# A change to a kernel

A Trainium2 kernel in Tile. Each change is traced through the code before it is run; then its result is given, and at the end why.

## The inputs

From the reference program:

~~~python
D_MODEL = 1024
BATCH = 1
SEQ = 128
DEPTH = 2
DEC_BATCH = 1
DEC_SEQ = 512
PAST_LEN = 128
N_GROUPS = 4
GROUP_W = D_MODEL // N_GROUPS
HEAD_DIM = 64
CONV_CH = GROUP_W
CONV_WIDTH = 3
SGU_W = GROUP_W
SGU_HEADS = SGU_W // HEAD_DIM
CHUNK = 128
MLA_HEADS = 4
MLA_NOPE = 64
MLA_ROPE = 32
MLA_V = GROUP_W // MLA_HEADS
MLA_Q_LORA = D_MODEL // 4
MLA_KV_LORA = D_MODEL // 8
SWA_HEADS = GROUP_W // HEAD_DIM
SWA_KV_HEADS = 2
SWA_GROUP = SWA_HEADS // SWA_KV_HEADS
SWA_WINDOW = 128
SWA_BLOCK = 128
Q_BLOCK = 128
MLP_HIDDEN = 4 * D_MODEL
GRID_W = 64
ROPE_THETA = 10000.0
EPS = 1e-6
N_MOD = 6
IN_COLS = 3 * CONV_CH + 2 * SGU_W + MLA_Q_LORA + MLA_KV_LORA + MLA_ROPE + (SWA_HEADS + 2 * SWA_KV_HEADS) * HEAD_DIM
MLA_SCALE = (MLA_NOPE + MLA_ROPE) ** -0.5
SWA_SCALE = HEAD_DIM ** -0.5
NEG_INF = -1e30
kernel_name = 'hybrid_flow_prefix_step'
~~~

The reference program's inputs, by name, type and shape:

~~~text
x_prompt: float32 [1, 128, 1024]
x_sample: float32 [1, 512, 1024]
cache_mla_ckv: float32 [1, 2, 128, 128]
cache_mla_kpe: float32 [1, 2, 128, 32]
cache_swa_k: float32 [1, 2, 128, 2, 64]
cache_swa_v: float32 [1, 2, 128, 2, 64]
c: float32 [1, 1024]
c_ctx: float32 [1024]
w_ada: float32 [2, 1024, 6144]
b_ada: float32 [2, 6144]
norm1: float32 [2, 1024]
norm2: float32 [2, 1024]
w_in: float32 [2, 1024, 2208]
conv_w: float32 [2, 3, 256]
sgu_norm: float32 [2, 256]
sgu_w: float32 [2, 4, 128, 128]
sgu_b: float32 [2, 4, 128]
mla_q_norm: float32 [2, 256]
mla_w_q_up: float32 [2, 256, 384]
mla_kv_norm: float32 [2, 128]
mla_w_kv_up: float32 [2, 128, 512]
swa_sink: float32 [2, 4]
w_out: float32 [2, 1024, 1024]
mlp_w1: float32 [2, 1024, 4096]
mlp_w2: float32 [2, 4096, 1024]
final_norm: float32 [1024]
~~~

## The kernel

This version passes the check below. Parts that the changes do not touch are left out, as marked.

~~~python
from contextlib import ExitStack
import numpy as np
import concourse.bass as bass
import concourse.tile as tile
from concourse import mybir
from concourse._compat import with_exitstack
from concourse.masks import make_identity
F32 = mybir.dt.float32
F32R = mybir.dt.float32r
BF16 = mybir.dt.bfloat16
AF = mybir.ActivationFunctionType
ALU = mybir.AluOpType
AX = mybir.AxisListType
PSUM = bass.MemoryType.PSUM
D = 1024
KT = 8
LAT = 512
CTX = 128
TOK = LAT + CTX
DEPTH = 2
HID = 4096
EPS = 1e-6
MLA_SCALE = 96 ** -0.5
SWA_SCALE = 0.125
GELU_C = 0.044715
K_FIRST = (0, 1, 2, 3, 6, 7, 4, 5)
K_PAIRS = (0, 4, 1, 5, 2, 6, 3, 7)
NB = 4
C1 = ((1, 1),)
C2 = ((1, 1, 0), (1, 0, 0))
GELU_S = float(np.sqrt(2.0 / np.pi))
HALVES = ((0, 384), (384, 256))
HT = TOK // 2
REGIONS = (((0, 384, 0),), ((384, 128, 0), (512, 128, 1)))
U_SQ, U_SK, U_AC, U_AX, U_AB = 0, 2, 3, 5, 7
U_W1 = 9
U_W2 = 41
N_UNITS = 73
V_BADA, V_N1, V_N2, V_QN, V_CW, V_SB, V_END = 0, 48, 56, 64, 66, 72, 76
R_KV, R_SG, R_SINK, R_END = 0, 128, 384, 388
@with_exitstack
def step_kernel(ctx, tc, xT, wf, wt, wt3, wo1, wo2, wq, wkvs, wada, wnat, wnat2, vec, rows, fnorm, cvec, cache, kpec,
                masks, rope_s, rope_q, rope_k, o_y, o_ckv, o_kpe, o_k, o_v):
    nc = tc.nc
    const = ctx.enter_context(tc.tile_pool(name="const", bufs=1))
    pool_a = ctx.enter_context(tc.tile_pool(name="pa", bufs=12))
    pool_b = ctx.enter_context(tc.tile_pool(name="pb", bufs=6))
    pool_p = ctx.enter_context(tc.tile_pool(name="pp", bufs=5))
    rawp = ctx.enter_context(tc.tile_pool(name="raw", bufs=3))
    hlp = ctx.enter_context(tc.tile_pool(name="hl", bufs=4))
    t2 = ctx.enter_context(tc.tile_pool(name="t2", bufs=3))
    sm = ctx.enter_context(tc.tile_pool(name="sm", bufs=2))
    mm = ctx.enter_context(tc.tile_pool(name="mm", bufs=2, space=PSUM))
    fl = ctx.enter_context(tc.tile_pool(name="fl", bufs=2, space=PSUM))
    s2 = ctx.enter_context(tc.tile_pool(name="s2", bufs=2, space=PSUM))
    phase = {}
    def open_phase(name, **pools):
        phase["stack"] = ExitStack()
        for key, bufs in pools.items():
            phase[key] = phase["stack"].enter_context(
                tc.tile_pool(name=f"{key}_{name}", bufs=bufs, reuse_waits="tile"))
    def close_phase():
        phase.pop("stack").close()
    uid = [0]
    def nm(s):
        uid[0] += 1
        return f"{s}_{uid[0]}"
    turn = [0]
    def bank(s="bk", which=None):
        if which is None:
            which = turn[0]
            turn[0] ^= 1
        return (mm, fl)[which].tile([128, 512], F32, tag=("mm", "fl")[which], name=nm(s))
    def bank2(s="bk2"):
        return s2.tile([128, 2, 512], F32, tag="s2", name=nm(s))
    def ta(shape, s, dt=F32R):
        return pool_a.tile(shape, dt, tag="a", name=nm(s))
    def tb(shape, s, dt=F32R):
        return pool_b.tile(shape, dt, tag="b", name=nm(s))
    def tp(shape, s):
        return pool_p.tile(shape, F32, tag="p", name=nm(s))
    def tt(shape, s, dt=F32R):
        return phase["pt"].tile(shape, dt, tag="t", name=nm(s))
    def pair():
        return [ta([128, 2, TOK], "y") for _ in range(2)]
    def tmp2(shape, s):
        return t2.tile(shape, F32, tag="t2", name=nm(s))
    def f(ap):
        return ap.bitcast(F32)
    x = const.tile([128, KT, TOK], F32, name="x")
    cb = const.tile([128, 2, D], F32, name="cb")
    cs = const.tile([128, 2, KT], F32, name="cs")
    nc.sync.dma_start(out=cs, in_=cvec)
    vecs = []
    for l in range(DEPTH):
        vecs.append(const.tile([128, V_END], F32, name=f"vec{l}"))
# ... lines 97 to 99 left out
    ident = const.tile([128, 128], F32, name="ident")
    make_identity(nc, ident)
    ones = const.tile([128, 1], F32, name="ones")
    nc.vector.memset(ones, 1.0)
    mhalf = const.tile([128, 8], F32, name="mhalf")
    nc.gpsimd.memset(mhalf, -0.5)
    fn = const.tile([128, KT], F32, name="fn")
    def late_consts():
        nc.sync.dma_start(out=vecs[1], in_=vec[1])
        nc.sync.dma_start(out=fn, in_=fnorm)
    ce = const.tile([128, 2, KT], F32, name="ce")
# ... lines 111 to 114 left out
    def broadcast_c():
        for g in range(2):
            for j in range(2):
                ps = bank("cb")
                for i in range(4):
                    k = 4 * j + i
                    nc.tensor.matmul(ps[:, 128 * i:128 * (i + 1)], lhsT=cs[:, g, k:k + 1].to_broadcast([128, 128]),
                                     rhs=ident, start=True, stop=True)
                nc.scalar.copy(cb[:, g, 512 * j:512 * (j + 1)], ps)
    modt = [const.tile([128, 2, 48], F32, name=f"mod{l}") for l in range(DEPTH)]
    mods = [[modt[l][:, g, :] for g in range(2)] for l in range(DEPTH)]
    gains = [[[const.tile([128, KT], F32, name=f"gain{l}{g}{n}") for n in range(2)] for g in range(2)]
             for l in range(DEPTH)]
    def ada_tile(l, ct, pool=None):
        raw = pool([128, D], "adaw", F32) if pool else rawp.tile([128, D], F32, tag="raw", name=nm("adaw"))
        nc.sync.dma_start(out=raw, in_=wada[l, ct])
        junk = bank2("junk").rearrange("p a b -> p (a b)")
        for g in range(2):
            nc.vector.tensor_tensor_reduce(
                out=raw if g else junk, in0=raw, in1=cb[:, g, :], op0=ALU.mult, op1=ALU.add, scale=1.0,
                scalar=vecs[l][:, V_BADA + ct:V_BADA + ct + 1], accum_out=mods[l][g][:, ct:ct + 1])
        v, k = divmod(ct, KT)
        if v in (1, 4):
            gain(l, v // 4, k, 1)
    def gain(l, n, k, w):
        base, c0 = (V_N1, V_N2)[n], (KT, 4 * KT)[n] + k
        for g in range(2):
            nc.vector.scalar_tensor_tensor(
                out=gains[l][g][n][:, k:k + w], in0=mods[l][g][:, c0:c0 + w], scalar=1.0,
                in1=vecs[l][:, base + k:base + k + w], op0=ALU.add, op1=ALU.mult)
    class AdaRows:
        def __init__(self, k0, nk):
            self.k0, self.nk = k0, nk
            self.ps = bank2("adar") if nk == 4 else bank("adar").rearrange("p (v n) -> p v n", v=2)
        def step(self, k, raw):
            w = 128 * self.nk
            for v in range(2):
                nc.tensor.matmul(self.ps[0:2, v, :], lhsT=cs[:, :, k], rhs=raw[:, w * v:w * v + w],
                                 start=(k == 0 and (v == 0 or self.nk == 4)),
                                 stop=(k == KT - 1 and (v == 1 or self.nk == 4)))
        def finish(self):
            k0, nk = self.k0, self.nk
            r = ta([128, 2, 128 * nk], "adas", F32)
            nc.scalar.copy(r[0:2], self.ps[0:2])
            pt = bank("adat")
# ... lines 160 to 165 left out
                nc.vector.tensor_tensor(
                    out=modt[0][:, :, c0:c0 + nk].rearrange("p g k -> p k g"),
                    in0=pt[:, 2 * nk * v:2 * nk * (v + 1)].rearrange("p (k g) -> p k g", g=2),
                    in1=vecs[0][:, V_BADA + c0:V_BADA + c0 + nk].unsqueeze(2).to_broadcast([128, nk, 2]), op=ALU.add)
            gain(0, 0, k0, nk)
    def ada_stream():
        for v in range(2, 6):
            for k in range(KT):
                yield 0, v * KT + k
        for v in (0, 1, 3, 4, 5, 2):
            for k in range(KT):
                yield 1, v * KT + k
    ada_it = ada_stream()
    def ada_steps(n, pool=None):
        for _ in range(n):
            t = next(ada_it, None)
            if t is not None:
                ada_tile(*t, pool)
    def load_unit(src, n=1024, pool=False):
        raw = rawp.tile([128, 1024], F32, tag="raw", name=nm("raw"))
        nc.sync.dma_start(out=raw[:, :n], in_=src)
        hl = hlp.tile([128, 2, 1024], F32R, tag="hl", name=nm("hl"))
        nc.scalar.copy(hl[:, 0, :n], raw[:, :n])
        (nc.gpsimd if pool else nc.vector).tensor_sub(hl[:, 1, :n], raw[:, :n], f(hl[:, 0, :n]))
        return hl
    def transpose(out, src):
        nc.tensor.transpose(out, src, ident)
    def mm3(out, lhs, rhs, start, stop, more=False):
        nc.tensor.matmul(out, lhsT=lhs[0], rhs=rhs[0], start=start, stop=False, skip_group_check=more)
        nc.tensor.matmul(out, lhsT=lhs[0], rhs=rhs[1], start=False, stop=False, skip_group_check=more)
        nc.tensor.matmul(out, lhsT=lhs[1], rhs=rhs[0], start=False, stop=stop, skip_group_check=more)
    def split(h_out, l_out, src):
        nc.scalar.copy(h_out, src)
        nc.vector.tensor_sub(l_out, src, f(h_out))
    class Norm:
        def __init__(self):
            self.rb = None
            self.s = tp([128, TOK], "ss")
        def add(self, k, t0, n, pool=False):
            if k == 0:
                nc.scalar.activation(self.s[:, t0:t0 + n], x[:, k, t0:t0 + n], AF.Square)
                return
            sq = tmp2([128, 384], "sq")
            nc.scalar.activation(sq[:, :n], x[:, k, t0:t0 + n], AF.Square)
            (nc.gpsimd if pool else nc.vector).tensor_add(self.s[:, t0:t0 + n], self.s[:, t0:t0 + n], sq[:, :n])
        def start(self):
            for k in range(KT):
                for t0, n in HALVES:
                    self.add(k, t0, n)
            self.rb = tp([128, TOK], "rbs")
            for half in range(2):
                rb = self.rstd(half)
                t0, n = HALVES[half]
                nc.scalar.copy(self.rb[:, t0:t0 + n], rb[:, :n])
        def rstd(self, half):
            t0, n = HALVES[half]
            nt = n // 128
            two = bank2("rb")
            rb, ps = two[:, 0, :], two[:, 1, :]
            for i in range(nt):
                nc.tensor.matmul(ps[:, i:i + 1], lhsT=self.s[:, t0 + 128 * i:t0 + 128 * (i + 1)],
                                 rhs=ones, start=True, stop=True)
            st = sm.tile([128, 2, 4], F32, tag="nst", name=nm("nst"))
# ... lines 229 to 236 left out
    def first_modulate():
# ... lines 238 to 242 left out
        for k in range(KT):
            raw = (tb if k % 2 == 0 or k >= 6 else tt)([128, D], "adan", F32)
            nc.sync.dma_start(out=raw, in_=wnat[k])
            ar.step(k, raw)
        ts = [None] * KT
        for i in range(3):
            two = ta([128, 2, TOK], "xr", F32)
            ts[2 * i], ts[2 * i + 1] = two[:, 0, :], two[:, 1, :]
        ts[6], ts[7] = tp([128, TOK], "xr"), tp([128, TOK], "xr")
        for k in range(KT):
            nc.vector.tensor_mul(ts[k], x[:, k, :], norm.rb)
        ar.finish()
        for k in (6, 7):
            ada_tile(0, k, tb)
            ada_tile(0, KT + k, tb)
        ar = AdaRows(4, 2)
        for k in range(0, KT, 2):
            raw = tb([128, 2, 512], "adan", F32)
            nc.sync.dma_start(out=raw, in_=wnat2[:, k:k + 2, :])
            for i in range(2):
# ... lines 263 to 271 left out
        late_consts()
        return h
    class Modulate:
        def __init__(self, norm, l, which):
            self.norm, self.l, self.which, self.sh = norm, l, which, (0, 24)[which]
            self.h, self.rb = [None] * KT, [None] * 2
            self.hf = None
        def step(self, half, k):
            if half == 0:
                self.h[k] = ta([128, 2, TOK], "h")
            if k == 0:
                self.rb[half] = self.norm.rstd(half)
            b0 = HALVES[half][0]
            t = tmp2([128, 384], "mt")
            for t0, n, g in REGIONS[half]:
                o = t0 - b0
                nc.vector.scalar_tensor_tensor(
                    out=t[:, o:o + n], in0=x[:, k, t0:t0 + n], scalar=gains[self.l][g][self.which][:, k:k + 1],
                    in1=self.rb[half][:, o:o + n], op0=ALU.mult, op1=ALU.mult)
            for t0, n, g in REGIONS[half]:
                o = t0 - b0
                shift = mods[self.l][g][:, self.sh + k:self.sh + k + 1]
                hh = self.h[k][:, 0, t0:t0 + n]
                nc.scalar.activation(hh, t[:, o:o + n], AF.Identity, bias=shift)
                if self.hf is not None and self.hf[k % 4] is not None:
                    nc.scalar.activation(self.hf[k % 4][:, k // 4, t0:t0 + n], t[:, o:o + n], AF.Identity,
                                         bias=shift)
                nc.vector.scalar_tensor_tensor(
                    out=self.h[k][:, 1, t0:t0 + n], in0=t[:, o:o + n], scalar=shift,
                    in1=f(hh), op0=ALU.add, op1=ALU.subtract)
    class Final:
        def __init__(self, norm):
            self.norm, self.rb, self.h = norm, [None] * 2, None
        def step(self, half, k):
            t0, n = HALVES[half]
            if k == 0:
                self.rb[half] = self.norm.rstd(half)
            if k % 2 == 0:
                self.y = ta([128, 2, 384], "yo", F32)
            nc.vector.scalar_tensor_tensor(out=self.y[:, k % 2, :n], in0=x[:, k, t0:t0 + n], scalar=fn[:, k:k + 1],
                                           in1=self.rb[half][:, :n], op0=ALU.mult, op1=ALU.mult)
            if k % 2:
                (nc.sync if k % 4 == 1 else nc.scalar).dma_start(out=o_y[:, k - 1:k + 1, t0:t0 + n],
                                                                 in_=self.y[:, :, :n])
    class Blocks(Modulate):
        def keep(self):
            self.hf = [cb.rearrange("p a b -> p (a b)")[:, :2 * TOK].rearrange("p (a b) -> p a b", a=2)
                       if self.l == DEPTH - 1 else None]
            self.hf += [tb([128, 2, TOK], "hf", F32) for _ in range(3)]
        def keep_rest(self):
            if self.hf[0] is None:
                self.hf[0] = phase["me"].tile([128, 2, TOK], F32, tag="s", bufs=2, name=nm("hf"))
                n = HALVES[0][1]
                for z in range(2):
                    nc.vector.tensor_add(self.hf[0][:, z, :n], f(self.h[4 * z][:, 0, :n]), f(self.h[4 * z][:, 1, :n]))
        def sums(self, s):
            if s == 0:
                self.op = {k: [None] * 4 for k in ("b11", "b21", "b22", "t1", "t2", "t3", "t4")}
            op = self.op
            if s % 2 == 0:
                t3 = phase["me"].tile([128, 2, 2, HT], F32R, tag="t3", bufs=1, name=nm("t3")) if s else \
                    tb([128, 2, 2, HT], "t3")
                for k, two in (("t2", ta([128, 2, 2, HT], "t2")), ("t3", t3), ("t1", ta([128, 2, 2, HT], "t1"))):
                    op[k][s], op[k][s + 1] = two[:, 0], two[:, 1]
            h1, h2 = self.h[s], self.h[4 + s]
            op["b11"][s], op["b21"][s], op["b22"][s] = h1[:, :, :HT], h2[:, :, :HT], h2[:, :, HT:]
            op["t4"][s] = h1[:, :, HT:]
            fx = self.hf[s]
            b11, b12, b21, b22 = fx[:, 0, :HT], fx[:, 0, HT:], fx[:, 1, :HT], fx[:, 1, HT:]
            t3, t2_ = tmp2([128, HT], "t3"), tmp2([128, HT], "t2")
            nc.vector.tensor_sub(t3, b12, b22)
            nc.vector.tensor_sub(b12, b11, b12)
            nc.vector.tensor_add(t2_, b22, b12)
            nc.vector.tensor_sub(b21, b21, t2_)
            for k, src in (("t2", t2_), ("t3", t3), ("t1", b12), ("t4", b21)):
                split(op[k][s][:, 0, :], op[k][s][:, 1, :], src)
    def act(h, k, t0, n):
        return h[k][:, 0, t0:t0 + n], h[k][:, 1, t0:t0 + n]
    def gate_add(ps, m, half, l, gate, norm):
        b0 = HALVES[half][0]
        for t0, n, g in REGIONS[half]:
            nc.vector.scalar_tensor_tensor(
                out=x[:, m, t0:t0 + n], in0=ps[:, t0 - b0:t0 - b0 + n],
                scalar=mods[l][g][:, gate + m:gate + m + 1], in1=x[:, m, t0:t0 + n],
                op0=ALU.mult, op1=ALU.add)
        if norm is not None:
            norm.add(m, *HALVES[half], m < 6)
    def layer(l, h, next_norm, nxt):
        vl = vecs[l]
        lay = phase["lay"]
        wide = tt([128, 768], "wide", F32)
        nc.sync.dma_start(out=wide, in_=masks)
        msk = lay.tile([128, 768], BF16, tag="msk", name=nm("msk"))
        nc.vector.tensor_copy(msk, wide)
        rq = lay.tile([128, TOK], F32, tag="rq", name=nm("rq"))
        nc.sync.dma_start(out=rq, in_=rope_q)
        row = lay.tile([128, R_END], F32, tag="row", name=nm("row"))
        nc.sync.dma_start(out=row, in_=rows[l].partition_broadcast(128))
        nsink = lay.tile([128, 4], F32, tag="nsink", name=nm("nsink"))
        nc.vector.tensor_scalar_mul(nsink, row[:, R_SINK:R_SINK + 4], -1.0)
        sink = row[:, R_SINK:R_SINK + 4]
        def tm_block(srcs, kn, cols, evac):
            seq = (0, 1, 3, 2) if l == 0 else (0, 1, 2, 3)
            us = {i: load_unit(srcs[i], kn * cols, l == 0) for i in seq}
            ks = [i * kn + k for i in seq for k in range(kn)]
            if l == 0:
                ada_steps(4, tt)
            for tiles in ((0, 1, 2), (3, 4)):
                if len(tiles) == 3:
                    pss = {t: bank("tm") for t in tiles}
                else:
                    two = bank2("tm")
                    pss = {t: two[:, i, :] for i, t in enumerate(tiles)}
                for i in seq:
                    u = us[i]
                    for t in tiles:
                        for k in range(kn):
# ... lines 389 to 394 left out
        st = lay.tile([128, 3, 8], F32, tag="st", name=nm("st"))
        rstd = lay.tile([128, 3, 8], F32, tag="rstd", name=nm("rstd"))
        def tm_rstd(kind, tiles, width, pre=1.0):
            a, b = tiles[0], tiles[-1] + 1
            nc.vector.tensor_scalar(out=st[:, kind, a:b], in0=st[:, kind, a:b], scalar1=pre / width,
                                    scalar2=EPS, op0=ALU.mult, op1=ALU.add)
            nc.gpsimd.tensor_tensor(out=rstd[:, kind, a:b], in0=st[:, kind, a:b], in1=mhalf[:, a:b], op=ALU.pow)
        def sumsq(kind, t, src):
            junk = tmp2([128, 256], "junk")
            nc.scalar.activation(junk[:, :src.shape[-1]], src, AF.Square, accum_out=st[:, kind, t:t + 1])
# ... lines 405 to 435 left out
        def gelu2(out, ps):
            a = tmp2([128, 256], "ga")
            nc.scalar.activation(a, ps, AF.Square)
            nc.vector.scalar_tensor_tensor(out=a, in0=a, scalar=1.0 / GELU_C, in1=ps, op0=ALU.add, op1=ALU.mult)
            nc.scalar.activation(a, a, AF.Tanh, scale=GELU_S * GELU_C)
            nc.vector.scalar_tensor_tensor(out=out, in0=a, scalar=1.0, in1=ps, op0=ALU.add, op1=ALU.mult)
        def evac_u(t, ps):
# ... lines 443 to 452 left out
            if t == 4:
                nc.sync.dma_start(out=o_ckv[l], in_=ckv[:, 4, :])
        kw = tb([128, 2, TOK], "kw")
        vw = tb([128, 5, 2, 2, 64], "vw")
        vctx = lay.tile([128, 128], F32, tag="vctx", name=nm("vctx"))
        slot_of = (0, 1, 3, 4)
# ... lines 459 to 479 left out
        tm_block([wt3[l, i] for i in range(4)], 2, 288, evac_q)
        ws = load_unit(wkvs[l, :, 512:1024], 512)
        wsH, wsL = (ws[:, s, 0:512].rearrange("p (h q) -> p h q", h=4) for s in range(2))
        for hd in range(4):
# ... lines 484 to 487 left out
            nc.vector.scalar_tensor_tensor(
                out=u_t[:, :, d0:d0 + 64], in0=ps[:, :320].rearrange("p (t d) -> p t d", t=5),
                scalar=vl[:, V_SB + hd:V_SB + hd + 1], in1=u_t[:, :, d0:d0 + 64],
                op0=ALU.add, op1=ALU.mult)
        fillers = [wf[l, U_SK], wf[l, U_SQ], wf[l, U_SQ + 1]]
        fillers += [wf[l, un + c] for c in range(2) for un in (U_AC, U_AX, U_AB)] + [wo1[l, m] for m in range(8)]
        loaded = []
        def next_unit():
            while fillers and len(loaded) < 2:
                src = fillers.pop(0)
                loaded.append(load_unit(src, src.shape[-1]))
            return loaded.pop(0)
        def fm_tile():
            u = next_unit()
            out = []
            for t0, n in HALVES:
                ps = bank("fm", 1)
                for k in range(KT):
                    mm3(ps[:, :n], (u[:, 0, 128 * k:128 * (k + 1)], u[:, 1, 128 * k:128 * (k + 1)]),
                        act(h, k, t0, n), k == 0, k == KT - 1)
                out.append(ps)
                if t0 == 0:
                    yield
            ada_steps(1)
            return out
        def run(gen):
            for _ in gen:
                pass
        rs = tt([128, 2, LAT], "rs", F32)
        nc.sync.dma_start(out=rs, in_=rope_s)
        cc = tp([128, 2, 128], "cc")
        nc.sync.dma_start(out=cc, in_=cache[l, :, 1:3, :])
        qw = [tb([128, 2, TOK], "qw") for _ in range(2)]
        xc = lay.tile([128, 3, 128], F32, tag="xc", name=nm("xc"))
        split(kw[:, 0, 256:384], kw[:, 1, 256:384], cc[:, 0, :])
        split(vw[:, 2, :, 0, :], vw[:, 2, :, 1, :], cc[:, 1, :].rearrange("p (n d) -> p n d", n=2))
        def qk(i):
            pss = yield from fm_tile()
            raw, tmp = tp([128, LAT], "fr"), tp([128, LAT], "ft")
            sc = -SWA_SCALE if i < 2 else 1.0
            nc.scalar.activation(raw[:, 0:384], pss[0][:, 0:384], AF.Copy, scale=sc)
# ... lines 529 to 542 left out
        def sgu_fm():
            for c in range(2):
                for t0, n in HALVES:
                    ps = bank("sgut", 1)
                    for i in range(n // 128):
                        transpose(ps[:, 128 * i:128 * (i + 1)], u_t[:, t0 // 128 + i, 128 * c:128 * (c + 1)])
                    yield
                    nc.scalar.activation(y_sgu[c][:, 0, t0:t0 + n], ps[:, :n], AF.Copy, scale=0.5)
                    nc.vector.scalar_tensor_tensor(
                        out=y_sgu[c][:, 1, t0:t0 + n], in0=ps[:, :n], scalar=0.5,
                        in1=f(y_sgu[c][:, 0, t0:t0 + n]), op0=ALU.mult, op1=ALU.subtract)
        y_conv = pair()
        cbuf = [None] * 4
        def conv_c(c):
            pc = yield from fm_tile()
            t, y = tt([128, TOK], "ct", F32), tp([128, TOK], "cy")
            cbuf[2 * c], cbuf[2 * c + 1] = t, y
            for (t0, n), ps in zip(HALVES, pc):
                nc.scalar.copy(t[:, t0:t0 + n], ps[:, :n])
        def conv_x(c):
            t, y = cbuf[2 * c], cbuf[2 * c + 1]
            px = yield from fm_tile()
            for (t0, n), ps in zip(HALVES, px):
                nc.vector.tensor_mul(t[:, t0:t0 + n], t[:, t0:t0 + n], ps[:, :n])
            w = vl[:, V_CW + 3 * c:V_CW + 3 * c + 3]
            nc.scalar.activation(y, t, AF.Copy, scale=w[:, 1:2])
            for a, b in ((0, LAT), (LAT, TOK)):
                nc.vector.scalar_tensor_tensor(out=y[:, a + 1:b], in0=t[:, a:b - 1], scalar=w[:, 0:1],
                                               in1=y[:, a + 1:b], op0=ALU.mult, op1=ALU.add)
                nc.vector.scalar_tensor_tensor(out=y[:, a:b - 1], in0=t[:, a + 1:b], scalar=w[:, 2:3],
                                               in1=y[:, a:b - 1], op0=ALU.mult, op1=ALU.add)
        def conv_b(c):
            y = cbuf[2 * c + 1]
            pb = yield from fm_tile()
            for (t0, n), ps in zip(HALVES, pb):
                nc.vector.tensor_mul(y[:, t0:t0 + n], y[:, t0:t0 + n], ps[:, :n])
            split(y_conv[c][:, 0, :], y_conv[c][:, 1, :], y)
        y_swa = pair()
        RNG = ((0, 3), (0, 4), (1, 4), (2, 3))
        MSK = (384, 128, 128, 0)
        ORDER = ((0, 1, 2, 3), (2, 3, 4, 1))
        def finish(pv, dst, kt, r0, q0, n):
            yt = tmp2([128, 256], "yt")
            r = slice(r0, r0 + 64)
            nc.scalar.copy(yt[0:64, :n], pv[64:128, :n])
            nc.vector.tensor_add(yt[r, :n], pv[0:64, :n], yt[0:64, :n])
            split(dst[kt][r, 0, q0:q0 + n], dst[kt][r, 1, q0:q0 + n], yt[r, :n])
        PS, PTS = {}, {}
        def swa_front(i):
# ... lines 592 to 594 left out
            S = bank2("S")
            P = PS[i] = [tp([128, 512], "P") for _ in range(2)]
            a = sm.tile([128, 4, 2], F32, tag="as", name=nm("as"))
# ... lines 598 to 617 left out
        def swa_back(i):
            hq, hf = divmod(i, 2)
            n, g = divmod(hq, 2)
            P = PS.pop(i)
            PT = [tt([128, 2, 2, 256], "PT") for _ in range(2)]
# ... lines 623 to 645 left out
        def ctx_softmax(S, P, snk):
            a = sm.tile([128, 4, 4], F32, tag="ac", name=nm("ac"))
# ... lines 648 to 665 left out
        def ctx_transpose(P):
            ps = bank("ptc", 0)
            for i in range(4):
                transpose(ps[:, 128 * i:128 * i + 128], P[:, i, :])
            nc.scalar.copy(P.rearrange("p a b -> p (a b)"), ps)
        def swa_ctx_front():
            S2 = bank2("sc")
            S = [S2[:, i // 2, 128 * (i % 2):128 * (i % 2) + 128] for i in range(4)]
            for hq in range(4):
                n, g = divmod(hq, 2)
                r = slice(64 * n, 64 * n + 64)
                nc.tensor.matmul(S[hq], lhsT=xc[r, g, :], rhs=xc[r, 2, :], start=True, stop=True)
            P = PS["ctx"] = tt([128, 4, 128], "pc", F32)
            ctx_softmax(S, P, True)
            yield
        def swa_ctx_back():
            P = PS.pop("ctx")
            ctx_transpose(P)
            yield
            pv = bank("pvc", 0).rearrange("p (n q) -> p n q", n=4)
            for hq in range(4):
                n, g = divmod(hq, 2)
                nc.tensor.matmul(pv[64 * g:64 * g + 64, n, :], lhsT=vctx[:, 64 * n:64 * n + 64],
                                 rhs=P[:, hq, :], start=True, stop=True)
            for n in range(2):
                split(y_swa[n][:, 0, LAT:], y_swa[n][:, 1, LAT:], pv[:, n, :])
        def out_tile(m, half, parts, nrm):
            t0, n = HALVES[half]
            ps = bank("out", 1)
            for i, (k, u, c0) in enumerate(parts):
                mm3(ps[:, :n], (u[:, 0, c0:c0 + 128], u[:, 1, c0:c0 + 128]), act(ys, k, t0, n),
                    i == 0, i == len(parts) - 1)
            gate_add(ps, m, half, l, 16, nrm)
        def parts1(u):
            return [(k, u, 128 * k) for k in range(6)]
        def out1(m):
            parts = parts1(next_unit())
            out_tile(m, 0, parts, None)
            if m < NB:
                yield
                out_tile(m, 1, parts, None)
            if l == 0 and m < 7:
                ada_steps(1)
        up = {}
        cqT = [ta([128, 2, TOK], "cqT") for _ in range(2)]
        def mla_cq():
            for c in range(2):
                for t0, n in HALVES:
                    ps = bank("cqt", 0)
                    for i in range(n // 128):
                        transpose(ps[:, 128 * i:128 * (i + 1)], cq[:, t0 // 128 + i, 128 * c:128 * (c + 1)])
                    g = vl[:, V_QN + c:V_QN + c + 1]
                    nc.scalar.activation(cqT[c][:, 0, t0:t0 + n], ps[:, :n], AF.Copy, scale=g)
                    nc.vector.scalar_tensor_tensor(
                        out=cqT[c][:, 1, t0:t0 + n], in0=ps[:, :n], scalar=g, in1=f(cqT[c][:, 0, t0:t0 + n]),
                        op0=ALU.mult, op1=ALU.subtract)
                    yield
        ckvT = ta([128, 2, TOK], "ckvT")
        ckx = lay.tile([128, 2, 128], F32R, tag="ckx", name=nm("ckx"))
        kx = lay.tile([128, 4, 128], F32, tag="kx", name=nm("kx"))
        qx = lay.tile([128, 4, 128], F32, tag="qx", name=nm("qx"))
        vm = [ta([128, 5, 2, 2, 64], "vm") for _ in range(2)]
        vmx = lay.tile([128, 256], F32, tag="vmx", name=nm("vmx"))
        kk = [tb([128, 2, TOK], "kk") for _ in range(2)]
        NOPE = (slice(0, 64), slice(64, 128))
        ROPE = (slice(64, 128), slice(0, 64))
# ... lines 732 to 812 left out
        def mla_front(i):
            hd, hf = divmod(i, 2)
            ke, qq = kk[hd % 2], qqs[hd]
            P = PS[i] = [tp([128, TOK], "Pm") for _ in range(2)]
            a = sm.tile([128, 4, 2], F32, tag="as", name=nm("as"))
            for j in range(2):
                c = 2 * hf + j
                S = bank2("S")
# ... lines 821 to 830 left out
        def mla_back(i):
            hd, hf = divmod(i, 2)
            P = PS.pop(i)
            PT = [tt([128, 2, 2, 256], "PTm") for _ in range(3)]
            for b in range(3):
                ps = bank("pt", 0)
                nk = 2 if b < 2 else 1
                for i in range(nk):
                    kt = 2 * b + i
                    for j in range(2):
                        transpose(ps[:, 256 * i + 128 * j:256 * i + 128 * j + 128],
                                  P[j][:, 128 * kt:128 * kt + 128])
                split(PT[b][:, 0, 0:nk].rearrange("p a b -> p (a b)"),
                      PT[b][:, 1, 0:nk].rearrange("p a b -> p (a b)"), ps[:, :256 * nk])
                if b:
                    yield
            pv = bank("pv", 0)
            seq = [(s, kt) for kt in range(4) for s in range(2)] + [(1, 4), (0, 4)]
            for z, (s, kt) in enumerate(seq):
                v = vm[hd // 2][:, kt, hd % 2]
                lhs = v.rearrange("p s d -> p (s d)") if s == 0 else v[:, 0, :]
                nc.tensor.matmul(pv[0:128 if s == 0 else 64, 0:256], lhsT=lhs, rhs=PT[kt // 2][:, s, kt % 2, :],
                                 start=(z == 0), stop=(z == len(seq) - 1))
            finish(pv, y_mla, hd // 2, 64 * (hd % 2), 256 * hf, 256)
        def mla_ctx_front():
            S = bank2("sc")[:, 0, :].rearrange("p (h k) -> p h k", h=4)
            for hd in range(4):
                nc.tensor.matmul(S[:, hd, :], lhsT=qx[:, hd, :], rhs=kx[:, hd, :], start=True, stop=True)
            P = PS["ctx"] = tp([128, 4, 128], "pc")
            ctx_softmax(S, P, False)
            yield
        def mla_ctx_back():
            P = PS.pop("ctx")
            ctx_transpose(P)
            yield
            pv = bank("pvc", 0).rearrange("p (n q) -> p n q", n=4)
            for hd in range(4):
                r0 = 64 * (hd % 2)
                nc.tensor.matmul(pv[r0:r0 + 64, hd // 2, :], lhsT=vmx[:, 64 * hd:64 * hd + 64],
                                 rhs=P[:, hd, :], start=True, stop=True)
            for n in range(2):
                split(y_mla[n][:, 0, LAT:], y_mla[n][:, 1, LAT:], pv[:, n, :])
        qqs = [None] * 4
        def q_pair(pair):
            for i in range(2):
                qqs[2 * pair + i] = (tb if pair == 0 else ta)([128, 2, LAT], "qq")
            yield from mla_q(pair, qqs[2 * pair:2 * pair + 2])
        y_mla = []
        def side():
            yield from qk(1)
            yield
            for c in range(2):
                yield from conv_c(c)
                yield
                yield from conv_x(c)
                yield
                yield from conv_b(c)
                yield
        def pairs(fronts, backs, fill, counts):
            run(fronts[0])
            for i, back in enumerate(backs):
                if i + 1 < len(fronts):
                    run(fronts[i + 1])
                n = counts[i % len(counts)]
                for z in range(len(n)):
                    for _ in range(n[z]):
                        next(fill, None)
                    next(back, None)
                run(back)
        def load_up():
            up["kv"] = load_unit(wkvs[l, :, 0:512], 512)
            up["q"] = load_unit(wq[l])
        run(qk(2))
        run(qk(0))
# ... lines 905 to 910 left out
        for piece in (mla_ckv(), mla_cq(), mla_kpe(), mla_k(0), q_pair(0), mla_v()):
            run(piece)
        y_mla.extend(tb([128, 2, TOK], "ymla") for _ in range(2))
        ys = y_conv + y_sgu + y_swa + y_mla
        def side2():
            for m in range(8):
                yield from out1(m)
                yield
        def second():
            run(mla_k(1))
            run(q_pair(1))
            yield from mla_front(4)
        s_ = side2()
        pairs([mla_front(i) for i in range(4)] + [second(), mla_front(5), mla_ctx_front(), mla_front(6), mla_front(7)],
              [mla_back(i) for i in range(6)] + [mla_ctx_back(), mla_back(6), mla_back(7)], s_, C2)
        run(s_)
        norm2 = Norm()
        mod = Blocks(norm2, l, 1)
        uo = [load_unit(wo2[l, i]) for i in range(2)]
        def parts2(m):
            return [(6 + k, uo[m // 4], 512 * k + 128 * (m % 4)) for k in range(2)]
        def out2(m, half, parts):
            out_tile(m, half, parts, norm2)
        for m in range(8):
            out2(m, 0, parts2(m))
        for m in range(NB):
            out2(m, 1, parts2(m))
        done = 0
        for m in range(NB, 8):
            out2(m, 1, parts1(load_unit(wo1[l, m], 768)) + parts2(m))
            while m > NB and done * (7 - NB) < 6 * (m - NB):
                if done == 0:
                    mod.keep()
                mod.step(0, K_PAIRS[done])
                done += 1
        mod.step(0, K_PAIRS[6])
        mod.step(0, K_PAIRS[7])
        close_phase()
        open_phase(f"mlp{l}", me=1)
        me = phase["me"]
        class Pair:
            def __init__(self, p):
                self.p = p
                pool = (lambda: me.tile([128, 2, TOK], F32R, tag="u", bufs=2, name=nm("u"))) if p % 3 == 0 \
                    else (lambda: tb([128, 2, TOK], "u"))
                self.u = [pool(), pool()]
                self.r, self.q = [None] * 2, [None] * 2
            def plain(self, us, i, half, tail=None):
                t0, n = HALVES[half]
                ps = bank("w1")
                u, ui = us[i], self.u[i]
                for z, k in enumerate(K_PAIRS):
                    mm3(ps[:, :n], (u[:, 0, 128 * k:128 * (k + 1)], u[:, 1, 128 * k:128 * (k + 1)]),
                        act(mod.h, k, t0, n), z == 0, z == KT - 1)
                r, q = tp([128, 384], "rr")[:, :n], tp([128, 384], "rq")[:, :n]
                hh = ui[:, 0, t0:t0 + n]
                nc.scalar.activation(r, ps[:, :n], AF.Relu)
                nc.scalar.activation(hh, r, AF.Square)
                nc.scalar.activation(q, r, AF.Square)
                nc.vector.tensor_sub(ui[:, 1, t0:t0 + n], q, f(hh))
            def load(self):
                self.raw = []
                for i in range(2):
                    raw = rawp.tile([128, 2, 512], F32, tag="raw", name=nm("raw"))
                    nc.sync.dma_start(out=raw, in_=wf[l, U_W1 + 2 * self.p + i].rearrange("p (a b) -> p a b", a=2))
                    self.raw.append(raw)
            def hl(self, src, n=2):
                t = hlp.tile([128, 2, 2, 512], F32R, tag="hl", name=nm("hl"))
                split(t[:, 0, :n], t[:, 1, :n], src)
                return t
            def w1(self):
                self.wa = self.hl(self.raw[0])
            def w2(self):
                r1, r2 = self.raw
                s23, s14 = (me.tile([128, 2, TOK], F32, tag="s", bufs=2, name=nm("s"))[:, :, :512] for _ in range(2))
                nc.vector.tensor_add(s14[:, 0], r2[:, 0], r2[:, 1])
                nc.vector.tensor_add(s23[:, 0], r1[:, 0], s14[:, 0])
                nc.vector.tensor_add(s23[:, 1], r1[:, 0], r2[:, 0])
                nc.vector.tensor_add(s14[:, 1], r1[:, 1], s23[:, 0])
                self.ws23 = self.hl(s23)
                self.ws14 = self.hl(s14)
                self.w22 = self.hl(r2[:, 1:2], 1)
            def mul(self, ps, w, i, op, start):
                for s in range(4):
                    c = slice(128 * s, 128 * s + 128)
                    b = mod.op[op][s]
                    mm3(ps, (w[:, 0, i, c], w[:, 1, i, c]), (b[:, 0, :], b[:, 1, :]), start and s == 0, s == 3,
                        not start)
            def first(self):
                self.a = bank("qa")[:, :HT]
                self.mul(self.a, self.wa, 0, "b11", True)
                self.q1 = me.tile([128, HT], F32, tag="q1", bufs=1, name=nm("q1"))
                nc.scalar.copy(self.q1, self.a)
            def second(self):
                self.mul(self.a, self.wa, 1, "b21", False)
                self.r[0] = tp([128, TOK], "rr")
                nc.scalar.activation(self.r[0][:, :HT], self.a, AF.Relu)
            def square(self, i):
                r, u = self.r[i], self.u[i]
                nc.scalar.activation(u[:, 0, :], r, AF.Square)
                nc.scalar.activation(r, r, AF.Square)
                nc.vector.tensor_sub(u[:, 1, :], r, f(u[:, 0, :]))
            def rest(self):
                bv = bank("qb")[:, :HT]
                cd = bank2("qcd")
                c, d = cd[:, 0, :HT], cd[:, 1, :HT]
                self.mul(bv, self.ws23, 0, "t2", True)
                v, w = tmp2([128, HT], "V"), tmp2([128, HT], "W")
                nc.vector.tensor_sub(v, bv, self.q1)
                self.mul(c, self.ws23, 1, "t3", True)
                nc.vector.tensor_add(w, c, v)
                self.second()
                self.mul(d, self.ws14, 0, "t1", True)
                r0, r1 = self.r[0], tp([128, TOK], "rr")
                self.r[1] = r1
                nc.vector.tensor_sub(r1[:, HT:], w, d)
                self.mul(c, self.w22, 0, "t4", False)
                nc.vector.tensor_add(r1[:, :HT], c, v)
                nc.scalar.activation(r1, r1, AF.Relu)
                self.square(1)
                self.mul(d, self.ws14, 1, "b22", False)
                nc.vector.tensor_sub(r0[:, HT:], d, v)
                nc.scalar.activation(r0[:, HT:], r0[:, HT:], AF.Relu)
                self.square(0)
        def full(p):
            x_ = Pair(p)
            x_.load()
            x_.w1()
            x_.w2()
            x_.first()
            x_.rest()
            if l == 0:
                ada_steps(2)
            return x_.u
        def mlp2_tile(ut, u, m, half, nrm, go=None):
            t0, n = HALVES[half]
            ps = bank("w2")
            for k in range(4):
                c0 = 256 * k + 128 * (m % 2)
                mm3(ps[:, :n], (u[:, 0, c0:c0 + 128], u[:, 1, c0:c0 + 128]), act(ut, k, t0, n), k == 0, k == 3)
            if go is None:
                gate_add(ps, m, half, l, 40, nrm)
                return
            for a, w, g in REGIONS[half]:
                nc.scalar.activation(go[:, a:a + w], ps[:, a - t0:a - t0 + w], AF.Copy,
                                     scale=mods[l][g][:, 40 + m:41 + m])
            if half:
                nc.gpsimd.dma_start(out=x[:, m, :], in_=go, accum_op=ALU.add)
        def mlp2(j, ut):
            if j < 7:
                for i in range(4):
                    if l == 0:
                        ada_steps(1)
                    u = load_unit(wf[l, U_W2 + 4 * j + i])
                    for m in (2 * i, 2 * i + 1):
                        go = tp([128, TOK], "go") if l == 0 else None
                        for half in range(2):
                            mlp2_tile(ut, u, m, half, None, go)
            else:
                us = [load_unit(wf[l, U_W2 + 4 * j + i]) for i in range(4)]
                for m in range(8):
                    mlp2_tile(ut, us[m // 2], m, 0, next_norm)
                for m in range(8):
                    mlp2_tile(ut, us[m // 2], m, 1, next_norm)
                    if m >= 2:
                        nxt.step(0, m - 2)
                for half, k in ((0, 6), (0, 7)) + tuple((1, k) for k in range(KT)):
                    nxt.step(half, k)
        head = [Pair(p) for p in range(2)]
        ws = [load_unit(wf[l, U_W1 + i], pool=True) for i in range(4)]
        for half in range(2):
            for i in range(4):
                head[i // 2].plain(ws[2 * (i // 2):2 * (i // 2) + 2], i % 2, half)
                if half == 0 and i == 0:
                    mod.keep_rest()
                    for k in K_PAIRS:
                        mod.step(1, k)
        us = head[0].u + head[1].u
        for s in range(4):
            mod.sums(s)
        mlp2(0, us)
        us = full(2) + full(3)
        for j in range(1, 8):
            if j < 7:
                nxt_us = full(2 * j + 2)
            mlp2(j, us)
            if j < 7:
                us = nxt_us + full(2 * j + 3)
        close_phase()
        del phase["me"]
    open_phase("mix0", lay=1, pt=3)
    h = first_modulate()
    for l in range(DEPTH):
        if l:
            open_phase(f"mix{l}", lay=1, pt=3)
        norm = Norm()
        nxt = Modulate(norm, l + 1, 0) if l + 1 < DEPTH else Final(norm)
        layer(l, h, norm, nxt)
        h = nxt.h
def _rope(dim):
    rows = LAT // 64
    row = np.repeat(np.arange(rows, dtype=np.float32), 64)
    col = np.tile(np.arange(64, dtype=np.float32), rows)
    half = dim // 2
# ... lines 1115 to 1120 left out
    sign[2 * q:3 * q] = -1
    return np.cos(ang).astype(np.float32), (np.sin(ang) * sign).astype(np.float32)
def _fm(v):
    return np.swapaxes(v.reshape(v.shape[:-1] + (-1, 128)), -1, -2)
def _units(w, kts, cols):
    return w.reshape(kts, 128, cols).transpose(1, 0, 2).reshape(128, kts * cols)
def _pack(inp):
    c = np.ascontiguousarray
# ... lines 1129 to 1132 left out
    ab, ac, ax, u, v, cq, ckv, kpe, sq, sk, sv = np.split(
        w_in, np.cumsum([256, 256, 256, 256, 256, 256, 128, 32, 256, 128]), axis=-1)
    wf = np.empty((DEPTH, N_UNITS, 128, 1024), np.float32)
    wt = np.empty((DEPTH, 2, 4, 128, 768), np.float32)
    wt3 = np.empty((DEPTH, 4, 128, 576), np.float32)
    wo1 = np.empty((DEPTH, 8, 128, 768), np.float32)
    wo2 = np.empty((DEPTH, 2, 128, 1024), np.float32)
    wq = np.empty((DEPTH, 128, 1024), np.float32)
    wkvs = np.empty((DEPTH, 128, 1024), np.float32)
    for l in range(DEPTH):
        s4 = sq[l].reshape(D, 2, 2, 64)
        for g in range(2):
            wf[l, U_SQ + g] = _units(s4[:, :, g, :].reshape(D, 128), KT, 128)
        wf[l, U_SK] = _units(sk[l], KT, 128)
        for i in range(2):
            s = slice(128 * i, 128 * i + 128)
# ... lines 1149 to 1196 left out
    a["kpec"] = c(np.tile(inp["cache_mla_kpe"][0].transpose(0, 2, 1), (1, 4, 1)))
# ... lines 1198 to 1214 left out
_ORDER = ["xT", "wf", "wt", "wt3", "wo1", "wo2", "wq", "wkvs", "wada", "wnat", "wnat2", "vec", "rows", "fnorm", "cvec", "cache", "kpec",
          "masks", "rope_s", "rope_q", "rope_k"]
_OUTS = [(128, KT, TOK), (DEPTH, 128, 128), (DEPTH, 128, 32), (DEPTH, 128, 128), (DEPTH, 128, 128)]
def kernel(**inputs):
# ... lines 1219 to 1223 left out
    for name in _ORDER:
        arr = packed[name]
        arrays[f"in_{name}"] = arr
        args.append(nc.dram_tensor(f"in_{name}", arr.shape, mybir.dt.from_np(arr.dtype), kind="ExternalInput").ap())
    for i, shape in enumerate(_OUTS):
        args.append(nc.dram_tensor(f"out_{i}", shape, F32, kind="ExternalOutput").ap())
# ... lines 1230 to 1238 left out
~~~

## The check

Each version is built for the chip and then run in the instruction-level simulator with its race detector on. The run must end, and the outputs must be finite and agree with the reference within bounds. A version can fail by a data race, a semaphore race, a deadlock, NaN or inf, wrong values, a read of memory that it has not written, or a refusal by the build. The simulator fills memory that was never written with NaN and refuses most reads of bytes that still belong to an earlier tile. Tile gives a tile its slot at its first write; tiles of one tag take their slots in the order in which the code first writes them, while other ready work may be reordered; a deadlock over slots is found when the kernel is built. The race detector takes semaphore waits and drains, with what follows from them, as order. Queue order serves between TensorE's matmuls and transposes, except in the row-tile case below; on another engine it does not order a compute instruction's write after an earlier compute instruction's read, whatever the distance. It also counts as data races, when nothing orders them, two engines on one PSUM bank and 32-partition quadrant, reads included; two matmuls from different row tiles of one tiling mode into one bank and quadrant; and two Pool instructions in which different Q7 cores both read or both write the same 16 partitions, the cores being counted from each operand's start partition. A wait on an engine's compute instruction covers its earlier compute instructions. Most reads of SBUF or PSUM bytes last written under another tensor's name are refused, padding included.

## Change 1, to the kernel above

~~~diff
--- before.py
+++ after.py
@@ -172,9 +172,8 @@
         for v in range(2, 6):
             for k in range(KT):
                 yield 0, v * KT + k
-        for v in (0, 1, 3, 4, 5, 2):
-            for k in range(KT):
-                yield 1, v * KT + k
+        for ct in range(48):
+            yield 1, ct
     ada_it = ada_stream()
     def ada_steps(n, pool=None):
         for _ in range(n):
@@ -293,7 +292,7 @@
                 shift = mods[self.l][g][:, self.sh + k:self.sh + k + 1]
                 hh = self.h[k][:, 0, t0:t0 + n]
                 nc.scalar.activation(hh, t[:, o:o + n], AF.Identity, bias=shift)
-                if self.hf is not None and self.hf[k % 4] is not None:
+                if self.hf is not None:
                     nc.scalar.activation(self.hf[k % 4][:, k // 4, t0:t0 + n], t[:, o:o + n], AF.Identity,
                                          bias=shift)
                 nc.vector.scalar_tensor_tensor(
@@ -315,15 +314,8 @@
                                                                  in_=self.y[:, :, :n])
     class Blocks(Modulate):
         def keep(self):
-            self.hf = [cb.rearrange("p a b -> p (a b)")[:, :2 * TOK].rearrange("p (a b) -> p a b", a=2)
-                       if self.l == DEPTH - 1 else None]
+            self.hf = [cb.rearrange("p a b -> p (a b)")[:, :2 * TOK].rearrange("p (a b) -> p a b", a=2)]
             self.hf += [tb([128, 2, TOK], "hf", F32) for _ in range(3)]
-        def keep_rest(self):
-            if self.hf[0] is None:
-                self.hf[0] = phase["me"].tile([128, 2, TOK], F32, tag="s", bufs=2, name=nm("hf"))
-                n = HALVES[0][1]
-                for z in range(2):
-                    nc.vector.tensor_add(self.hf[0][:, z, :n], f(self.h[4 * z][:, 0, :n]), f(self.h[4 * z][:, 1, :n]))
         def sums(self, s):
             if s == 0:
                 self.op = {k: [None] * 4 for k in ("b11", "b21", "b22", "t1", "t2", "t3", "t4")}
@@ -336,8 +328,13 @@
             h1, h2 = self.h[s], self.h[4 + s]
             op["b11"][s], op["b21"][s], op["b22"][s] = h1[:, :, :HT], h2[:, :, :HT], h2[:, :, HT:]
             op["t4"][s] = h1[:, :, HT:]
-            fx = self.hf[s]
-            b11, b12, b21, b22 = fx[:, 0, :HT], fx[:, 0, HT:], fx[:, 1, :HT], fx[:, 1, HT:]
+            if self.hf is None:
+                fx = [tp([128, TOK], "hf") for _ in range(2)]
+                for z, hz in enumerate((h1, h2)):
+                    nc.vector.tensor_add(fx[z], f(hz[:, 0, :]), f(hz[:, 1, :]))
+            else:
+                fx = [self.hf[s][:, z, :] for z in range(2)]
+            b11, b12, b21, b22 = fx[0][:, :HT], fx[0][:, HT:], fx[1][:, :HT], fx[1][:, HT:]
             t3, t2_ = tmp2([128, HT], "t3"), tmp2([128, HT], "t2")
             nc.vector.tensor_sub(t3, b12, b22)
             nc.vector.tensor_sub(b12, b11, b12)
@@ -508,7 +505,8 @@
                 out.append(ps)
                 if t0 == 0:
                     yield
-            ada_steps(1)
+            if l == 0:
+                ada_steps(1)
             return out
         def run(gen):
             for _ in gen:
@@ -704,7 +702,7 @@
             if m < NB:
                 yield
                 out_tile(m, 1, parts, None)
-            if l == 0 and m < 7:
+            if l == 0 and m < 3:
                 ada_steps(1)
         up = {}
         cqT = [ta([128, 2, TOK], "cqT") for _ in range(2)]
@@ -925,6 +923,7 @@
               [mla_back(i) for i in range(6)] + [mla_ctx_back(), mla_back(6), mla_back(7)], s_, C2)
         run(s_)
         norm2 = Norm()
+        blocks = l == DEPTH - 1
         mod = Blocks(norm2, l, 1)
         uo = [load_unit(wo2[l, i]) for i in range(2)]
         def parts2(m):
@@ -939,7 +938,7 @@
         for m in range(NB, 8):
             out2(m, 1, parts1(load_unit(wo1[l, m], 768)) + parts2(m))
             while m > NB and done * (7 - NB) < 6 * (m - NB):
-                if done == 0:
+                if done == 0 and blocks:
                     mod.keep()
                 mod.step(0, K_PAIRS[done])
                 done += 1
@@ -948,12 +947,13 @@
         close_phase()
         open_phase(f"mlp{l}", me=1)
         me = phase["me"]
+        J0 = 1 if blocks else 5
         class Pair:
-            def __init__(self, p):
+            def __init__(self, p, u=None):
                 self.p = p
-                pool = (lambda: me.tile([128, 2, TOK], F32R, tag="u", bufs=2, name=nm("u"))) if p % 3 == 0 \
+                pool = (lambda: me.tile([128, 2, TOK], F32R, tag="u", bufs=2, name=nm("u"))) if (p - J0 + 1) % 3 == 0 \
                     else (lambda: tb([128, 2, TOK], "u"))
-                self.u = [pool(), pool()]
+                self.u = u or [pool(), pool()]
                 self.r, self.q = [None] * 2, [None] * 2
             def plain(self, us, i, half, tail=None):
                 t0, n = HALVES[half]
@@ -982,7 +982,8 @@
                 self.wa = self.hl(self.raw[0])
             def w2(self):
                 r1, r2 = self.raw
-                s23, s14 = (me.tile([128, 2, TOK], F32, tag="s", bufs=2, name=nm("s"))[:, :, :512] for _ in range(2))
+                s23 = me.tile([128, 2, 512], F32, tag="s", bufs=2, name=nm("s"))
+                s14 = me.tile([128, 2, 512], F32, tag="s", bufs=2, name=nm("s"))
                 nc.vector.tensor_add(s14[:, 0], r2[:, 0], r2[:, 1])
                 nc.vector.tensor_add(s23[:, 0], r1[:, 0], s14[:, 0])
                 nc.vector.tensor_add(s23[:, 1], r1[:, 0], r2[:, 0])
@@ -1039,9 +1040,16 @@
             x_.w2()
             x_.first()
             x_.rest()
-            if l == 0:
-                ada_steps(2)
             return x_.u
+        def two_plain(j):
+            get = tb if j % 2 == 0 else ta
+            two = [Pair(2 * j + i, [get([128, 2, TOK], "u") for _ in range(2)]) for i in range(2)]
+            for i in range(4):
+                w = load_unit(wf[l, U_W1 + 4 * j + i])
+                for half in range(2):
+                    two[i // 2].plain([w, w], i % 2, half)
+                ada_steps((3, 2, 2, 1)[i] if j == 1 else (2, 2, 1, 1)[i])
+            return two[0].u + two[1].u
         def mlp2_tile(ut, u, m, half, nrm, go=None):
             t0, n = HALVES[half]
             ps = bank("w2")
@@ -1059,13 +1067,13 @@
         def mlp2(j, ut):
             if j < 7:
                 for i in range(4):
-                    if l == 0:
-                        ada_steps(1)
                     u = load_unit(wf[l, U_W2 + 4 * j + i])
                     for m in (2 * i, 2 * i + 1):
                         go = tp([128, TOK], "go") if l == 0 else None
                         for half in range(2):
                             mlp2_tile(ut, u, m, half, None, go)
+                    if l == 0:
+                        ada_steps((2, 1, 1, 1)[i] if j < J0 - 1 else (1, 1, 1, int(j < J0))[i])
             else:
                 us = [load_unit(wf[l, U_W2 + 4 * j + i]) for i in range(4)]
                 for m in range(8):
@@ -1076,21 +1084,24 @@
                         nxt.step(0, m - 2)
                 for half, k in ((0, 6), (0, 7)) + tuple((1, k) for k in range(KT)):
                     nxt.step(half, k)
-        head = [Pair(p) for p in range(2)]
+        head = [Pair(p, None if blocks else [tb([128, 2, TOK], "u") for _ in range(2)]) for p in range(2)]
         ws = [load_unit(wf[l, U_W1 + i], pool=True) for i in range(4)]
         for half in range(2):
             for i in range(4):
                 head[i // 2].plain(ws[2 * (i // 2):2 * (i // 2) + 2], i % 2, half)
                 if half == 0 and i == 0:
-                    mod.keep_rest()
                     for k in K_PAIRS:
                         mod.step(1, k)
         us = head[0].u + head[1].u
+        for j in range(J0 - 1):
+            cur = us
+            us = two_plain(j + 1)
+            mlp2(j, cur)
         for s in range(4):
             mod.sums(s)
-        mlp2(0, us)
-        us = full(2) + full(3)
-        for j in range(1, 8):
+        mlp2(J0 - 1, us)
+        us = full(2 * J0) + full(2 * J0 + 1)
+        for j in range(J0, 8):
             if j < 7:
                 nxt_us = full(2 * j + 2)
             mlp2(j, us)
~~~

### Trace

1. Diff hunks, in order.
 - `ada_stream`: layer 1 tiles now come as 0..47, still 48.
 - `step`: the inner None test on `hf` is dropped.
 - `keep`: `hf[0]` is always `cb`; `keep_rest` is removed.
 - `sums`: when `hf` is None, two `tp` tiles (tag p, 5 slots) get hi+lo of `h[s]` and `h[4+s]`.
 - `fm_tile` calls `ada_steps` only for l == 0; `out1` only for m < 3.
 - `blocks` guards `keep`; `J0` is 1 or 5; `Pair` takes an optional `u`, and its pool choice is shifted by `J0`.
 - `w2`: s tiles become `[128, 2, 512]`, tag s, 2 slots.
 - `full` loses `ada_steps(2)`; `two_plain` is new and uses tags a, b, raw, hl, p.
 - `mlp2` changes its ada counts; `head` for layer 0 takes four tb tiles; the loop over `J0 - 1` precedes `sums`.

2. Is every modulation column written before it is read? The stream is 32 + 48 = 80 tiles. In layer 0, `tm_block` gives 4 per call. One call is printed (`wt3`), and `wt` has leading size 2 per layer, so three calls give 12; the two `wt` calls lie in left-out lines. `fm_tile` runs for qk(2), qk(0), qk(1) and six conv pieces, which matches the nine fillers ahead of `wo1`: 9 more, 21. `out1` adds 3, total 24.

3. Layer 0 order is v=2,3,4,5, eight each. The first 8 are gates 16..23, read by `out_tile`: present at 21. `mod.step` reads shift 24+k and the gains from v=4, which are stream tiles 8..23: total 24, exactly done after `out1(2)`, and `run(s_)` precedes `Blocks`. Closed with no spare.

4. Gate 40+m needs tiles 24..31. `us = two_plain(j + 1)` runs before `mlp2(j, cur)`, and for j == 1 it steps 3+2+2+1 = 8, total 32. `mlp2(0)` then reads columns 40..47, all written. Closed.

5. Is the remainder complete before layer 1? `two_plain(2..4)` give 6 each: 18. `mlp2` j=0..3 give 5 each: 20; j=4 gives 4; j=5,6 give 3 each: 6. 32+18+20+4+6 = 80. The first layer 1 read is `nxt.step(0, 0)` in `mlp2(7)`, after all 80. `gain` runs inside `ada_tile` for v 1 and 4, with `vecs[1]` loaded by `late_consts`. Removing the layer 1 call in `fm_tile` therefore removes only empty steps.

6. Does `cb` as `hf[0]` collide with ada reads? `keep` runs only with `blocks`, at l=1, when the stream is exhausted. The view takes 1280 of 2048 elements. Both halves and all eight k are written by `step` for l=1, since `keep` precedes the first `step`. Layer 0 has `hf` None, so `step` skips the second write.

7. Are the W1 units packed so that `plain` may read those formerly used by `full`? `_pack` is partly left out. `plain` reads unit columns 128k with h[k]. `first` multiplies `wa[..., 0, c]` with h[s] and `second` uses `wa[..., 1, c]` with h[4+s]: column 512+128s is 128(4+s), the same order.

8. The second unit could be negated, since `w2` uses additions. Let R1=(A,B) and R2=(C,D). Then s23[0]=A+C+D, s23[1]=A+C, s14[1]=B+A+C+D. With t2=b22+b11-b12, t3=b12-b22 and t4=b21-t2, the first half of r1 is (A+C)t3 + D·t4 + (A+C+D)t2 - A·b11. The A terms: b12-b22+b22+b11-b12-b11 = 0. The C terms: b12-b22+b22+b11-b12 = b11. The D terms: t4+t2 = b21. The result is C·b11+D·b21, so R2 holds the direct, unnegated weights. `plain` on them gives the same product.

9. Unit indices: `two_plain` loads U_W1+4j+i for pair 2j+i//2, member i%2, and `full` used U_W1+2p+i: equal. `plain([w, w], i % 2, half)` picks w either way and fills that member. Both halves cover 384+256 = 640 columns. The result is four tiles, as `act(ut, k, ...)` wants.

10. Does `sums` spoil h for a later plain product? `op["t4"][s] = h1[:, :, HT:]` overwrites h. The layer 0 plain products end with `two_plain(4)`, ahead of the `sums` loop. Inside `sums`, fx is added from full h1 and h2 before the splits, and each s touches only its own h pair. Both halves of h were written, by step(0, ...) and by step(1, ...) in the head.

11. Tag a, 12 slots, layer 0: mod.h holds 8. `two_plain(1)` takes 4, read last by `mlp2(1)`; `two_plain(3)` takes 4 after that in program order, read last by `mlp2(3)`. `sums` then takes t2, t1 at s=0 and s=2: 4. The peak is 12. The `ys` tiles in a end with the last out tile, before these writes. `nxt.h` writes follow `full(15)`, the last reader of the operands.

12. Tag b, 6 slots: head 4, freed by `mlp2(0)`; `two_plain(2)` 4, freed by `mlp2(2)`; `two_plain(4)` 4, plus t3 in `sums` = 5. After `mlp2(4)`: (p-4)%3==0 puts pairs 10 and 13 in me; 11, 12, 14, 15 use b. Peaks are t3+11+12 = 5, t3+12+14 = 5, t3+14+15 = 5. Pair 13 takes the me slots after `mlp2(5)` releases pair 10. For l=1, (p-J0+1)%3 equals p%3, the former assignment. No cycle.

13. Tag p, 5 slots: `sums` holds 2 and releases them at each s; norm2.s ends at rstd(1), next_norm.s is first written in `mlp2(7)`. `plain` needs 2, `go` 1. Tag hl, 4 slots: `two_plain` keeps one unit at a time; the head's four are read out before. Tag raw: no holder waits on a later load. Tag s: s14 and s23 together need two slots, and the hl splits free them.

14. Space: s shrinks from 5120 to 4096 bytes per slot, and p tiles are 2560 bytes as before; no pool grows. The `sums` adds are VectorE, SBUF to SBUF, both inputs from partition 0, so the quadrant hazard the Trainium skill gives under "VectorE: DVE Perf Modes" does not arise.

15. mod.rb[1] is consumed before any `two_plain` junk bank, and each mm3 group of `plain` and `mlp2_tile` starts with start=True in a bank of its own. The accumulating DMA into x is unchanged, and `sums` reads h, not x.

16. Weighing: no fault found. The riskiest access is the gate read 40+m in `mlp2(0)`, closed by `ada_steps((3, 2, 2, 1)[i] if j == 1 ...)` bringing the count to exactly 32; next is the plain read of later W1 units, closed by the algebra in step 8. The residual risk is the tm_block count in left-out lines. The forecast is a pass.

Verdict before the run: it passes the check (chance of passing: 90 in 100).

### Result

The version passed the check. It also gave the right result on a Trainium2 chip.

## Why change 1 passed

A near version read memory that it had not written, or went out of bounds:

~~~text
RuntimeError: Attempt to read data for sbuf tensor mod1_115 (id: 17) accessed memory that's uninitialized
~~~

From that version to this one:

~~~diff
--- before.py
+++ after.py
@@ -1074,5 +1074,5 @@
                             mlp2_tile(ut, u, m, half, None, go)
                     if l == 0:
-                        ada_steps((2, 1, 1, 1)[i] if j < J0 - 1 else (1, 1, 1, 0)[i])
+                        ada_steps((2, 1, 1, 1)[i] if j < J0 - 1 else (1, 1, 1, int(j < J0))[i])
             else:
                 us = [load_unit(wf[l, U_W2 + 4 * j + i]) for i in range(4)]
~~~

The easiest thing to break was the count of modulation tiles. `ada_stream` yields 32 tiles for layer 0 and 48 for layer 1, and this version calls `ada_steps` only in layer 0, so all 80 must be taken there.

- Mixing phase: 12 from `tm_block` (its call sites are partly left out), 9 from `fm_tile` and 3 from `if l == 0 and m < 3:`, making 24.
- `two_plain`: 8 + 6 + 6 + 6 = 26.
- `mlp2`: j = 0 to 3 take 5 each, making 20. With `J0` at 5, `int(j < J0)` makes j = 4 take 4, and j = 5 and 6 take 3 each.

The total is 24 + 26 + 20 + 4 + 6 = 80.

The near version had `(1, 1, 1, 0)[i]`, so j = 4 took 3 and the total was 79. With `for ct in range(48)` the tile left out is layer 1, column 47, in `mod1`. The message names `mod1_115` as uninitialized. It names no reader; likely it is the layer 1 gate read `mods[l][g][:, gate + m:gate + m + 1]` at gate 40, m 7. The rule, that memory must be written before it is read, comes from the check and the message; the count comes from the code.

The trace in hindsight. The forecast was right. Step 5 decided it, with 32+18+20+4+6 = 80. That sum rests on step 2's three `tm_block` calls, two of them in left-out lines. The pass at 80 and the near failure at 79 fit that count and settle the doubt left in step 16.

Step 5 is false in "The first layer 1 read is `nxt.step(0, 0)`": `gain`, called from `ada_tile`, reads `mods[1]` earlier, for columns 8 to 15 and 32 to 39, each after its own tile wrote it. That is harmless. The first read of column 47 still follows all 80.

The recount bears out step 8's algebra and the slot peaks of steps 11 and 12: in layer 0, 12 of 12 for tag a and 5 of 6 for tag b. Step 16 ranked the layer 0 gate first; the near version broke at the end of layer 1's columns.

To carry over. When a change moves the steps of a shared generator between loops and drops the later callers, add up every call to the generator's exact length and check that the last item is taken before its first read, since `next(ada_it, None)` hides a surplus at the call, and a shortfall shows only at the read of what was left out.
